# A change to a kernel

A Trainium2 kernel in raw Bass. Each change is traced through the code before it is run; then its result is given, and at the end why.

## The inputs

From the reference program:

~~~python
D_MODEL = 1024
BATCH = 1
SEQ = 512
DEPTH = 1
EPS = 1e-6
D_MIX = D_MODEL
GLA_HEADS = 4
GLA_DK = 64
GLA_DV = 128
GLA_WIDTH = GLA_HEADS * GLA_DV
GLA_QK_WIDTH = GLA_HEADS * GLA_DK
GLA_GATE_RANK = 16
GLA_GATE_NORMALIZER = 16.0
GLA_CHUNK = 64
SSD_HEADS = 8
SSD_HEAD_DIM = 64
SSD_WIDTH = SSD_HEADS * SSD_HEAD_DIM
SSD_GROUPS = 2
SSD_STATE = 64
SSD_CONV = 4
SSD_CHUNK = 128
SSD_BC_WIDTH = SSD_GROUPS * SSD_STATE
SSD_CONV_DIM = SSD_WIDTH + 2 * SSD_BC_WIDTH
IN_SIZES = (GLA_QK_WIDTH, GLA_QK_WIDTH, GLA_WIDTH, GLA_GATE_RANK, GLA_WIDTH,
            SSD_WIDTH, SSD_CONV_DIM, SSD_HEADS)
IN_TOTAL = (2 * GLA_QK_WIDTH + 2 * GLA_WIDTH + GLA_GATE_RANK
            + SSD_WIDTH + SSD_CONV_DIM + SSD_HEADS)
PEER_HEADS = 8
PEER_KEYS = 128
PEER_EXPERTS = PEER_KEYS * PEER_KEYS
PEER_TOPK = 16
PEER_DQ = 256
PEER_HALF = PEER_DQ // 2
PEER_BLOCK = 128
CHUNK = 64
D_CONV = 1024
CONV_WIDTH = 3
HEAD_DIM = 64
N_HEADS = 16
D_ATT = N_HEADS * HEAD_DIM
Q_BLOCK = 128
def setup_inputs(seed=0):
    out = dict(first_inputs(seed))
    for name, value in second_inputs(seed + 1).items():
        if name != "x":
            out[name + "_2"] = value
    return out
def setup_inputs(seed=0):
    import zlib
    import numpy as np
    out = dict(_drawn_inputs(seed))
    spreads = {}
    factors = {'conv_b_2': 4.179, 'norm_final_g_2': 2.887}
    for name, (base, spread) in spreads.items():
        noise = np.random.default_rng([zlib.crc32(name.encode()), seed]).standard_normal(out[name].shape)
        drawn = base * np.exp(spread * noise) if base else spread * noise
        out[name] = jnp.asarray(drawn.astype(out[name].dtype))
    for name, factor in factors.items():
        out[name] = (out[name] * factor).astype(out[name].dtype)
    return out
~~~

## The kernel

This version passes the check below. Parts that the changes do not touch are left out, as marked.

~~~python
from contextlib import ExitStack
import numpy as np
import concourse.bass as bass
from concourse import mybir
F32 = mybir.dt.float32
BF16 = mybir.dt.bfloat16
I32 = mybir.dt.int32
U32 = mybir.dt.uint32
ALU = mybir.AluOpType
ACT = mybir.ActivationFunctionType
AX_X = mybir.AxisListType.X
P = 128
T = 512
TB = T // P
D = 1024
KT = D // P
EPS = 1e-6
NEG = -1.0e30
LOWEST = -3.4e38
GH, GDK, GDV, GC = 4, 64, 128, 64
GQK, GW, GRANK = GH * GDK, GH * GDV, 16
NGC = T // GC
GATE_NORM = 16.0
SH, SP_, SG, SN, SCONV = 8, 64, 2, 64, 4
SJ = SH // SG
SW = SH * SP_
XBC = SW + 2 * SG * SN
PH, PK, PTOP = 8, 128, 16
PE_N = PK * PK
SLOTS = PH * PTOP
CONVW = 3
AH, ADH = 16, 64
EG, EPG, DE = 4, 8, 512
NE = EG * EPG
CAP = 64
PASSES = T // CAP
CW = 2048
RING = 4
AHEAD = 3
N_P1F = (2 * GQK + XBC) // P // 2
N_P1T = 3 * 2
N_WOUT = 4
N_QUERY = 2 * PH // 2
N_KEYS = 1
N_U = PK // 2
N_V = PK // 2
N_CONV = 3 * KT // 2
N_CO = KT
N_V2 = 4
N_QK = KT
N_AO = KT
N_WO2 = 4
N_MOE = NE * 6
MOE_RING = 6
C_P1F = 0
C_P1T = C_P1F + N_P1F
C_WOUT = C_P1T + N_P1T
C_QUERY = C_WOUT + N_WOUT
C_KEYS = C_QUERY + N_QUERY
C_U = C_KEYS + N_KEYS
C_V = C_U + N_U
C_CONV = C_V + N_V
C_CO = C_CONV + N_CONV
C_V2 = C_CO + N_CO
C_QK = C_V2 + N_V2
C_AO = C_QK + N_QK
C_WO2 = C_AO + N_AO
C_MOE = C_WO2 + N_WO2
N_CHUNKS = C_MOE + N_MOE
# ... lines 70 to 76 left out
N_COLS = _at
SM_IN, SM_F, SM_R = 40, 16, EG + NE
O_IN, O_F, O_R = 0, KT * SM_IN, KT * (SM_IN + SM_F)
N_SPLIT = KT * (SM_IN + SM_F + SM_R)
O_G2 = N_SPLIT
N_SMALL = N_SPLIT + GQK
DT0 = 32
def MOE_GATE(e):
    return C_MOE + (0 if e == 0 else 4 + (e - 1) * 6)
def MOE_UP(e):
    return C_MOE + (2 if e == 0 else 4 + (e - 1) * 6 + 4)
def MOE_DOWN(e):
    return C_MOE + 4 + e * 6 + (2 if e < NE - 1 else 0)
def build_program(nc, w_all, x_in, cols_in, small_in, row_final, row_ffn2, row_final2, out):
    ctx = ExitStack()
    with ctx:
        def sb(name, shape, dt=F32):
            return ctx.enter_context(nc.sbuf_tensor(name, shape, dt))
        def sem(name):
            return ctx.enter_context(nc.semaphore(name))
# ... lines 97 to 121 left out
        ARENA = 19712
        arena = sb("arena", [P, ARENA])
        ps = ctx.enter_context(nc.psum_tensor("ps", [P, 8, 512], F32))
        def col(name, i=0, n=1):
            return cols[:, _cols[name] + i:_cols[name] + i + n]
        def view(at, *shape, dt=F32):
            n = int(np.prod(shape)) * (2 if dt == BF16 else 4) // 4
            assert at + n <= ARENA, (at, n)
            v = arena[:, at:at + n]
            if dt != F32:
                v = v.bitcast(dt)
            names = "abcd"[:len(shape)]
            return v.rearrange(f"p ({' '.join(names)}) -> p {' '.join(names)}",
                               **{c: s for c, s in zip(names, shape)}) if len(shape) > 1 else v
# ... lines 136 to 190 left out
        zero_b = sb("zero_b", [P, T], BF16)
        act_dram = nc.dram_tensor("act_dram", (N_U, P, 2 * T), F32, kind="Internal").ap()
        gate_dram = nc.dram_tensor("gate_dram", (8, P, PK, T // 8), F32, kind="Internal").ap()
# ... lines 194 to 217 left out
        x_g = view(4096, 2, 2, D, dt=BF16)
# ... lines 219 to 258 left out
        row_i = view(o, NE, dt=I32); o += NE
        idx = view(o, 2, dt=I32); o += 2
        x_dram = nc.dram_tensor("x_dram", (T, 2 * D), BF16, kind="Internal").ap()
        y_dram = nc.dram_tensor("y_dram", (PASSES * NE, CAP, D), F32, kind="Internal").ap()
# ... lines 263 to 298 left out
        s_done, s_out = sem("s_done"), sem("s_out")
# ... lines 300 to 306 left out
        pk_hi, pk_lo, x_st = sem("pk_hi"), sem("pk_lo"), sem("x_st")
# ... lines 308 to 310 left out
        xe_ld = [sem(f"xe_ld{p}") for p in range(2)]
        xe_tp, xe_hi, xe_lo = sem("xe_tp"), sem("xe_hi"), sem("xe_lo")
# ... lines 313 to 320 left out
        F_QUERY = F_P1 + 2 * N_P1F
        F_CONV = F_QUERY + 2 * N_QUERY
        F_CO = F_CONV + 2 * N_CONV
        F_QK = F_CO + 2 * N_CO
        F_AO = F_QK + 2 * N_QK
        G_P1, G_WOUT, G_V2, G_WO2 = 0, 3, 5, 7
        UNITS = [(h, qb) for h in range(AH) for qb in range(TB)]
# ... lines 328 to 342 left out
        PASS = N_MOE
        moe = lambda r, i, c: r * NE + 2 * i + c
        pairs_of = lambda r, i, c: r * (NE // 2) + i + c // 2
        def wait(eng, semaphore, count):
            if not isinstance(count, int) or count > 0:
                eng.wait_ge(semaphore, count)
        def every_expert(first, step, last):
            def one_pass(eng, r):
                first(r)
                with eng.Fori(0, (NE - 2) // 2) as i:
                    for c in (1, 2):
                        step(r, i, c)
                last(r)
            return one_pass
        def more_passes(eng, one_pass, gather=None):
            eng.wait_ge(rt_dest, 1)
            with eng.If(eng.value_load(n_rows_i[0:1, 0:1], min_val=0, max_val=T) > CAP):
                with eng.Fori(1, PASSES) as r:
                    one_pass(eng, r)
                if gather:
                    gather(PASSES)
            if gather:
                with eng.Else():
                    gather(1)
        block = ctx.enter_context(nc.Block())
        @block.sync
# ... lines 369 to 379 left out
            def one_pass(eng, r):
                for s in range(MOE_RING):
                    if s < RING:
                        sp.wait_ge(w_lo_done, C_MOE + r * PASS + (s + 1 - RING))
                    else:
                        sp.wait_ge(w_lo_done, C_MOE + r * PASS + (s + 1 - MOE_RING))
                        sp.wait_ge(rt_mm, 1)
                    sp.dma_start(moe_st[s], w_all[C_MOE + s]).then_inc(moe_ld[s], 16)
                with sp.Fori(1, PASS // MOE_RING) as i:
                    for s in range(MOE_RING):
                        sp.wait_ge(w_lo_done, C_MOE + r * PASS + i * MOE_RING + (s + 1 - MOE_RING))
                        sp.dma_start(moe_st[s], w_all[C_MOE + i * MOE_RING + s]).then_inc(moe_ld[s], 16)
# ... lines 392 to 398 left out
        def _(pool):
# ... lines 400 to 415 left out
            pool.wait_ge(const_step, 2)
            pool.tensor_scalar(tri_neg[:, :], tri_le[:, :], -1.0, None, ALU.mult)
            pool.iota(iota_i[:, :], [[1, P]], base=0, channel_multiplier=0)
            pool.iota(tok_i[:, :], [[P, TB]], base=0, channel_multiplier=1)
            pool.memset(zero_b[:, :], 0.0)
            pool.tensor_copy(neg_gt_b[:, :], neg_gt[:, :])
            pool.tensor_copy(ident_b[:, :], ident[:, :]).then_inc(const_step, 1)
            pool.wait_ge(const_step, 3)
            pool.tensor_copy(iota_f[:, :], iota_i[:, :])
            pool.tensor_copy(tok_f[:, :], tok_i[:, :])
            pool.tensor_copy(iota_b[:, :], iota_i[:, :]).then_inc(const_done, 1)
            for r in range(2):
                pool.dma_start(first_st[:, r, 0, :], cols_in[:, 0:4]).then_inc(u_stored[r], 16)
                pool.dma_start(first_st[:, r, 1, :], cols_in[:, 0:4]).then_inc(g_stored[r], 16)
                pool.dma_start(first_st[:, r, 2, :], cols_in[:, 0:4]).then_inc(y_stored[r], 16)
            def store_activations(i, c):
                pool.wait_ge(u_out, 16 * i + 2 * c + 4)
                pool.dma_start(act_dram[i * 8 + c], u_st[:, c % 2, :, :].rearrange("p j t -> p (j t)")).then_inc(u_stored[c % 2], 16)
            with pool.Fori(0, 4) as i:
                for c in range(8):
                    store_activations(i, c)
            with pool.Fori(4, 8) as i:
                for c in range(8):
                    store_activations(i, c)
                    if c % 4 == 3:
                        b = c // 4
                        pool.wait_ge(g_out, 4 + 2 * (16 * (i - 4) + 8 * b + 8))
                        pool.dma_start(gate_dram[(i - 4) * 2 + b], g_st[:, b, :, :]).then_inc(g_stored[b], 16)
            for r in range(2):
                pool.wait_ge(u_stored[r], 16 * (N_U // 2 + 1))
                pool.wait_ge(g_stored[r], 16 * 5)
            with pool.Fori(0, N_V // 4) as i:
                for c in range(4):
                    pool.wait_ge(h_mul, i * 4 + c + 1)
                    pool.dma_start(ga_in[:, c % 2, :, :].rearrange("p j t -> p (j t)"), act_dram[i * 4 + c]).then_inc(ga_ld[c % 2], 16)
                    pairs = gate_dram.rearrange("g p (n j) t -> n p g (j t)", j=2)
                    pool.dma_start(g_in[:, c % 2, :, :, :].rearrange("p g j t -> p g (j t)"), pairs[i * 4 + c]).then_inc(g_ld[c % 2], 16)
            pool.dma_start(row[:, :], row_final.to_broadcast([P, D])).then_inc(row_ld, 16)
            pool.wait_ge(row_used, 1)
            pool.dma_start(row[:, :], row_ffn2.to_broadcast([P, D])).then_inc(row_ld, 16)
            for tb in range(TB):
                pool.wait_ge(pk_lo, tb + 1)
                pool.dma_start(x_dram[tb * P:(tb + 1) * P, :], pk[:, tb, :, :].rearrange("p a d -> p (a d)")).then_inc(x_st, 16)
            pool.wait_ge(row_used, 2)
            pool.dma_start(row[:, :], row_final2.to_broadcast([P, D])).then_inc(row_ld, 16)
            def gather(r, i, c, free=False):
                if not free:
                    pool.wait_ge(xe_tp, 2 * moe(r, i, c) + 2)
                pool.tensor_copy(idx[0:CAP, c % 2:c % 2 + 1], row_i[0:CAP, bass.ds(2 * i + c, 1)])
                pool.drain()
                pool.indirect_dma_start(x_g[0:CAP, c % 2, :, :].rearrange("p a d -> p (a d)"), None, x_dram,
                                        bass.IndirectOffsetOnAxis(ap=idx[0:CAP, c % 2:c % 2 + 1], axis=0)).then_inc(xe_ld[c % 2], 16)
            def store(r, i, c):
                pool.wait_ge(y_out, moe(r, i, c) + 2)
                pool.dma_start(y_dram[moe(r, i, c)], y_st[0:CAP, c % 2, :]).then_inc(y_stored[c % 2], 16)
            def first(r):
                pool.wait_ge(rt_row, r + 1)
                pool.wait_ge(x_st, 16 * TB)
                gather(r, 0, 0, free=True)
                gather(r, 0, 1, free=True)
            def step(r, i, c):
                gather(r, i, c + 1)
                store(r, i, c - 1)
            def last(r):
                store(r, 0, NE - 2)
                store(r, 0, NE - 1)
                for p in range(2):
                    pool.wait_ge(y_stored[p], 16 * (pairs_of(r, 0, NE) + 1))
            one_pass = every_expert(first, step, last)
            one_pass(pool, 0)
            def gather_outputs(passes):
                for tb in range(TB):
                    for s in range(2):
                        pool.indirect_dma_start(y_g[:, tb, s, :], None, y_dram[0:passes * NE].rearrange("q r d -> (q r) d"),
                                                bass.IndirectOffsetOnAxis(ap=to_y[:, s, tb:tb + 1], axis=0)).then_inc(yg_ld[tb], 16)
            more_passes(pool, one_pass, gather_outputs)
        @block.tensor
        def _(pe):
            def chunk(n):
                pe.wait_ge(w_lo_done, n + 1)
            def mm3(dst, l_hi, l_lo, r_hi, r_lo, start, stop):
                pe.matmul(dst, l_hi, r_hi, start=start, stop=False)
                pe.matmul(dst, l_hi, r_lo, start=False, stop=False)
                return pe.matmul(dst, l_lo, r_hi, start=False, stop=stop)
            def feature_tile(f, n, half, r_hi, r_lo, bank=None):
                chunk(n)
                if bank is None and f >= 4:
                    pe.wait_ge(ft_out, f - 3)
                dst = ps[:, 4 + f % 4 if bank is None else bank, :]
                for kt in range(KT):
                    w = slice(half * D + kt * P, half * D + (kt + 1) * P)
                    last = mm3(dst, w_hi[:, n % RING, w], w_lo[:, n % RING, w], r_hi[:, kt, :], r_lo[:, kt, :],
                               kt == 0, kt == KT - 1)
                last.then_inc(ft_done, 1)
            def token_tiles(n, bank, l_hi, l_lo):
                for part in range(2):
                    chunk(n + part)
                    for tb in range(TB):
# ... lines 514 to 524 left out
            def transpose_rows(use):
                for kt in range(KT):
                    g = KT * use + kt
                    if g >= 2:
                        pe.wait_ge(tp_lo, g - 1)
                    for tb in range(TB):
                        if kt == 0:
                            pe.wait_ge(xn_done, TB * use + tb + 1)
                        last = pe.transpose(ps[:, g % 2, tb * P:(tb + 1) * P], xn[:, tb, kt * P:(kt + 1) * P], ident[:, :])
                    last.then_inc(tp_done, 1)
# ... lines 535 to 551 left out
            for j in range(2):
                pe.matmul(ps[:, 4 + j, :], small[0:GRANK, O_G2 + j * P:O_G2 + (j + 1) * P], sm[0:GRANK, :],
                          start=True, stop=True).then_inc(gate_mm, 1)
            pe.wait_ge(dt_done, 1)
            for tb in range(TB):
# ... lines 557 to 561 left out
            for s, tri in enumerate((tri_le, tri_gt, ones)):
                last = pe.matmul(ps[:, 6, s * TB * SH:(s + 1) * TB * SH].rearrange("p (t h) -> p t h", t=TB), tri[:, :], dta[:, :, 1, :], start=True, stop=True)
            last.then_inc(cum_mm, 1)
            pe.wait_ge(cum_exp, 1)
# ... lines 566 to 570 left out
            for hh in range(2):
                for c in range(NGC):
                    for j in range(2):
                        rows, t0 = slice(hh * GDK, (hh + 1) * GDK), c * GC
                        last = pe.matmul(ps[(c % 2) * GC:(c % 2 + 1) * GC, 4 + hh, ((c // 2) * 2 + j) * GC:((c // 2) * 2 + j + 1) * GC],
                                         qk[rows, 2 + j, t0:t0 + GC], qk[rows, j, t0:t0 + GC], start=True, stop=True)
                last.then_inc(gla_att, 1)
            pe.wait_ge(gla_ktc, 2)
            pe.wait_ge(tok_out, 3 * TB)
            for j in range(2):
                for c in range(NGC):
                    rows = slice((c % 2) * GC, (c % 2 + 1) * GC)
                    for hh in range(2):
                        h = 2 * j + hh
                        last = pe.matmul(ps[hh * GDK:(hh + 1) * GDK, j * 2 + c % 2, (c // 2) * GDV:(c // 2 + 1) * GDV],
                                         k_endT[rows, j, c // 2, hh * GDK:(hh + 1) * GDK],
                                         vT[rows, c // 2, h * GDV:(h + 1) * GDV], start=True, stop=True)
                last.then_inc(gla_st, 1)
            pe.wait_ge(gla_attc, 2)
            pe.wait_ge(gla_S, 1)
            for tb in range(TB):
# ... lines 592 to 594 left out
                for par in range(2):
                    rows, c = slice(par * GC, (par + 1) * GC), 2 * tb + par
                    for h in range(GH):
                        j, hh = h // 2, h % 2
                        pe.matmul(ps[rows, b, h * GDV:(h + 1) * GDV], att_s[rows, hh, 2 * tb + j, :],
                                  vT[rows, tb, h * GDV:(h + 1) * GDV], start=True, stop=True)
                        dk = slice(hh * GDK, (hh + 1) * GDK)
                        last = pe.matmul(ps[rows, b + 1 + hh, j * GDV:(j + 1) * GDV], qk[dk, j, c * GC:(c + 1) * GC],
                                         s_gla[dk, j, c, :], start=True, stop=True)
                last.then_inc(gla_o, 1)
            pe.wait_ge(silu_done, 6)
# ... lines 606 to 614 left out
            for tb in range(TB):
# ... lines 616 to 618 left out
                for g in range(SG):
                    for jj in range(SJ):
                        a_col = dta[:, tb, 1, g * SJ + jj:g * SJ + jj + 1].to_broadcast([P, P])
                        dst = ps[:, g, jj * P:(jj + 1) * P]
                        pe.matmul(dst, a_col, tri_le[:, :], start=True, stop=False)
                        pe.matmul(dst, tri_neg[:, :], a_col, start=False, stop=False)
                        pe.matmul(dst, ident_b[:, :], neg_gt_b[:, :], start=False, stop=True)
                    n = slice(g * SN, (g + 1) * SN)
                    pe.matmul(ps[:, 2 + g, 0:P], xc[n, 4, t0], xc[n, 5, t0], start=True, stop=True).then_inc(ssd_mm, 1)
                pe.wait_ge(xd_done, tb + 1)
                if tb >= 1:
# ... lines 630 to 655 left out
            def expert_tile(i, c, t):
                n = C_U + 8 * i + c
                if t == 0:
                    chunk(n)
                pe.wait_ge(u_out, 16 * i + 2 * c + t + 1)
                for kt in range(KT):
                    w = slice(t * D + kt * P, t * D + (kt + 1) * P)
                    last = mm3(ps[:, t, :], w_hi[:, c % RING, w], w_lo[:, c % RING, w], a_hi[:, kt, :], a_lo[:, kt, :],
                               kt == 0, kt == KT - 1)
                last.then_inc(u_done, 1)
            pe.wait_ge(ft_out, F_QUERY + 2 * N_QUERY)
            pe.drain().then_inc(u_done, 2)
            with pe.Fori(0, 4) as i:
                for c in range(8):
                    pe.wait_ge(s_out, 8 * i + c + 1)
                    for half in range(2):
                        q = 2 * c + half
                        rows = bass.ts(i, P)
                        last = mm3(ps[:, 2 + c % 2, half * PK:(half + 1) * PK], q_hi[:, q, rows], q_lo[:, q, rows],
                                   keys_hi[:, q, :], keys_lo[:, q, :], True, True)
                    last.then_inc(s_done, 1)
                    for t in range(2):
                        expert_tile(i, c, t)
# ... lines 679 to 715 left out
            for b in range(8):
                pe.matmul(ps[:, b, :], zero_b[:, 0:P], zero_b[:, :], start=False, stop=True).then_inc(peer_done, 1)
            transpose_rows(3)
            pe.wait_ge(tp_lo, 4 * KT)
# ... lines 720 to 735 left out
            def project_heads(j):
                if j:
                    pe.wait_ge(qk_out, 2 * j)
                feature_tile(F_QK + 2 * j, C_QK + j, 0, a_hi, a_lo, bank=6)
                feature_tile(F_QK + 2 * j + 1, C_QK + j, 1, a_hi, a_lo, bank=7)
# ... lines 741 to 743 left out
            for u in range(len(UNITS) + 2):
                if u < len(UNITS):
# ... lines 746 to 753 left out
                    pe.matmul(dst, head_b[:, h:h + 1].to_broadcast([P, P]), cum_b[:, 0:n], start=False, stop=False)
                    pe.matmul(ps[:, u % 2, qb * P:n], neg_gt_b[:, :], ident_b[:, :], start=False, stop=True).then_inc(at_s, 1)
                    if (hh, qb) == (0, 2) and j + 1 < AH // 2:
                        project_heads(j + 1)
# ... lines 758 to 802 left out
            last.then_inc(rt_all, 1)
            pe.drain().then_inc(xe_tp, 4)
            pe.drain().then_inc(moe_mm, RING)
            def expert_rows(r, i, c):
                pe.wait_ge(xe_ld[c % 2], 16 * (pairs_of(r, i, c) + 1))
                wait(pe, xe_hi, moe(r, i, c))
                wait(pe, xe_lo, moe(r, i, c))
                for a in range(2):
                    for kt in range(KT):
                        last = pe.matmul(ps[:, 6 + a, kt * CAP:(kt + 1) * CAP], x_g[0:CAP, c % 2, a, kt * P:(kt + 1) * P],
                                         ident_b[0:CAP, 0:CAP], start=True, stop=True)
                    last.then_inc(xe_tp, 1)
            def expert_in(r, i, c, k, bank):
                for part in range(2):
                    chunk(C_MOE + r * PASS + 12 * i + (k + part))
                    for j in range(4):
                        kt, w = part * 4 + j, slice(j * DE, (j + 1) * DE)
                        last = mm3(ps[0:CAP, bank, :], xeT[:, c % 2, 0, kt, :], xeT[:, c % 2, 1, kt, :],
                                   w_hi[:, (k + part) % RING, w], w_lo[:, (k + part) % RING, w], kt == 0, kt == KT - 1)
                    last.then_inc(moe_mm, 1)
            def expert_gate(r, i, c):
                wait(pe, sil_done, moe(r, i, c))
                pe.wait_ge(xe_hi, moe(r, i, c) + 1)
                pe.wait_ge(xe_lo, moe(r, i, c) + 1)
                expert_in(r, i, c, 6 * c - 2 if c else 0, 0)
            def expert_up(r, i, c):
                wait(pe, hid_mul, moe(r, i, c))
                expert_in(r, i, c, 6 * c + 2, 1)
            def expert_hidden(r, i, c):
                pe.wait_ge(hid_lo, moe(r, i, c) + 1)
                for a in range(2):
                    for f in range(DE // P):
                        n = a * (DE // P) + f
                        last = pe.matmul(ps[:, 4, n * CAP:(n + 1) * CAP], hid_b[0:CAP, a, f * P:(f + 1) * P], ident_b[0:CAP, 0:CAP],
                                         start=True, stop=True)
                last.then_inc(hid_tp, 1)
            def expert_down(r, i, c, k):
                pe.wait_ge(hid_c, moe(r, i, c) + 1)
                pe.wait_ge(y_out, moe(r, i, c) + 1)
                for part in range(2):
                    chunk(C_MOE + r * PASS + 12 * i + (k + part))
                    for half in range(2):
                        for j in range(2):
                            f, w = part * 2 + j, slice(j * D + half * 512, j * D + (half + 1) * 512)
                            last = mm3(ps[0:CAP, 2 + half, :], hidT[:, 0, f, :], hidT[:, 1, f, :],
                                       w_hi[:, (k + part) % RING, w], w_lo[:, (k + part) % RING, w], f == 0, f == DE // P - 1)
                    last.then_inc(moe_mm, 1)
            def first(r):
                pe.wait_ge(rt_tok, r + 1)
                for n in range(2 * TB):
                    last = pe.matmul(ps[0:CAP, 5, 0:NE], row_one[:, n // TB, n % TB, :], tok_e[:, n // TB, n % TB, :], start=n == 0, stop=n == 2 * TB - 1)
                last.then_inc(rt_sum, 1)
                expert_rows(r, 0, 0)
                expert_rows(r, 0, 1)
                expert_gate(r, 0, 0)
                expert_up(r, 0, 0)
            def step(r, i, c, more=True):
                expert_gate(r, i, c)
                expert_hidden(r, i, c - 1)
                if more:
                    expert_rows(r, i, c + 1)
                expert_down(r, i, c - 1, 6 * c)
                expert_up(r, i, c)
            def last(r):
                step(r, 0, NE - 1, more=False)
                expert_hidden(r, 0, NE - 1)
                expert_down(r, 0, NE - 1, 6 * NE - 2)
# ... lines 870 to 873 left out
        def _(act):
            split = [0]
            def hi(n, dst=None):
                act.wait_ge(w_ld[n % RING], 16 * (n // RING + 1))
                if n >= RING:
                    act.wait_ge(*used(n - RING))
                dst = w_hi[:, n % RING, :] if n != C_KEYS else keys_hi.rearrange("p q k -> p (q k)")
                act.activation(dst, w_st[:, n % RING, :], ACT.Copy).then_inc(w_hi_done, 1)
            def ahead(n):
                while split[0] <= min(n + AHEAD, C_MOE - 1):
                    hi(split[0])
                    split[0] += 1
            def norm(use):
                for tb in range(TB):
                    if use:
                        act.wait_ge(res_done, TB * (use - 1) + tb + 1)
                    else:
                        act.wait_ge(x_ld, 16 * TB)
                    act.activation(xn[:, tb, :], res[:, tb, :], ACT.Square, accum_out=ss[:, tb:tb + 1])
                act.drain()
                act.activation(sd[:, 0:TB], ss[:, 0:TB], ACT.Sqrt, scale=1.0 / D, bias=eps[:, :]).then_inc(sd_done, 1)
            def transposed(use, weight, dst=a_hi):
                for kt in range(KT):
                    act.wait_ge(tp_done, KT * use + kt + 1)
                    act.activation(dst[:, kt, :], ps[:, kt % 2, :], ACT.Copy, scale=weight(kt)).then_inc(tp_hi, 1)
# ... lines 899 to 996 left out
            def hi_in_loop(c, arrived, done, count):
                s = (c + AHEAD) % RING
                act.wait_ge(w_ld[s], arrived)
                act.wait_ge(done, count)
                act.activation(w_hi[:, s, :], w_st[:, s, :], ACT.Copy).then_inc(w_hi_done, 1)
            def gelu_tile(i, c, t):
                if t == 0:
                    act.wait_ge(u_stored[c % 2], 16 * (4 * i + c // 2 + 1))
                act.wait_ge(u_done, 16 * i + 2 * c + t + 3)
                act.activation(u_st[:, c % 2, t, :], ps[:, t, :], ACT.Gelu).then_inc(u_out, 1)
# ... lines 1007 to 1044 left out
            def conv_hi(j):
                act.wait_ge(cv_mul, j + 1)
                act.activation(c_hi[:, j, :], cv_s[:, j % 2, :], ACT.Copy).then_inc(cv_hi, 1)
# ... lines 1048 to 1071 left out
            def copy_heads(j):
                ahead(C_QK + j)
                act.wait_ge(ft_done, F_QK + 2 * j + 1)
                if j >= 2:
                    act.wait_ge(at_s, 8 * (j - 1))
                for hh in range(2):
                    rows = slice(hh * ADH, (hh + 1) * ADH)
                    last = act.activation(q_z[rows, j % 2, hh, :], ps[rows, 6, :], ACT.Copy, scale=ADH ** -0.5)
                last.then_inc(qk_out, 1)
                act.wait_ge(ft_done, F_QK + 2 * j + 2)
                act.activation(k_s[:, j % 2, :], ps[:, 7, :], ACT.Copy).then_inc(qk_out, 1)
# ... lines 1083 to 1097 left out
            def mix_high(j):
                act.wait_ge(mix_done, j + 1)
                act.activation(m_split[:, j, 0, :], mix_s[:, j % 2, :], ACT.Copy).then_inc(mix_hi, 1)
# ... lines 1101 to 1120 left out
            def hi_of(r, i, k):
                s = k % RING
                act.wait_ge(moe_ld[k % MOE_RING], 16 * (r * (PASS // MOE_RING) + 2 * i + (k // MOE_RING + 1)))
                act.wait_ge(moe_mm, r * PASS + 12 * i + (k + 1))
                act.activation(w_hi[:, s, :], moe_st[k % MOE_RING], ACT.Copy).then_inc(w_hi_done, 1)
            def rows_hi(r, i, c):
                act.wait_ge(xe_tp, 2 * moe(r, i, c) + 5)
                act.activation(xeT[:, c % 2, 0, :, :].rearrange("p k t -> p (k t)"), ps[:, 6, 0:KT * CAP], ACT.Copy).then_inc(xe_hi, 1)
            def silu(r, i, c, k):
                wait(act, hid_mul, moe(r, i, c))
                act.wait_ge(moe_mm, r * PASS + 12 * i + (k + 2 + RING))
                act.activation(sil[0:CAP, :], ps[0:CAP, 0, :], ACT.Silu).then_inc(sil_done, 1)
            def hidden_hi(r, i, c):
                act.wait_ge(hid_mul, moe(r, i, c) + 1)
                act.activation(hid_b[0:CAP, 0, :], hid_f[0:CAP, :], ACT.Copy).then_inc(hid_hi, 1)
            def hidden_copy(r, i, c):
                act.wait_ge(hid_tp, moe(r, i, c) + 1)
                act.activation(hidT.rearrange("p a f t -> p (a f t)"), ps[:, 4, 0:2 * DE // P * CAP], ACT.Copy).then_inc(hid_c, 1)
            def outputs(r, i, c, k):
                act.wait_ge(moe_mm, r * PASS + 12 * i + (k + 2 + RING))
                act.wait_ge(y_stored[c % 2], 16 * (pairs_of(r, i, c) + 1))
                act.activation(y_st[0:CAP, c % 2, :].rearrange("p (b n) -> p b n", b=2), ps[0:CAP, 2:4, :], ACT.Copy).then_inc(y_out, 1)
            def first(r):
                for k in range(AHEAD):
                    hi_of(r, 0, k)
                rows_hi(r, 0, 0)
                rows_hi(r, 0, 1)
                hi_of(r, 0, 3)
                hi_of(r, 0, 4)
                silu(r, 0, 0, 0)
                hi_of(r, 0, 5)
                hi_of(r, 0, 6)
            def step(r, i, c, more=True):
                k = 6 * c - 2
                hidden_hi(r, i, c - 1)
                hi_of(r, i, k + 3)
                hi_of(r, i, k + 4)
                hidden_copy(r, i, c - 1)
                silu(r, i, c, k)
                if more:
                    rows_hi(r, i, c + 1)
                hi_of(r, i, k + 5)
                hi_of(r, i, k + 6)
                outputs(r, i, c - 1, k + 2)
                hi_of(r, i, k + 7)
                if more:
                    hi_of(r, i, k + 8)
            def last(r):
                step(r, 0, NE - 1, more=False)
                hidden_hi(r, 0, NE - 1)
                hidden_copy(r, 0, NE - 1)
                outputs(r, 0, NE - 1, PASS - 2)
# ... lines 1173 to 1181 left out
        def _(dve):
            split = [0]
            def lo(n):
                dve.wait_ge(w_hi_done, n + 1)
                lo_n, hi_n = w_lo[:, n % RING, :], w_hi[:, n % RING, :]
                if n == C_KEYS:
                    lo_n, hi_n = (v.rearrange("p q k -> p (q k)") for v in (keys_lo, keys_hi))
                dve.tensor_tensor(lo_n, w_st[:, n % RING, :], hi_n, ALU.subtract).then_inc(w_lo_done, 1)
            def ahead(n):
                while split[0] <= min(n + AHEAD, C_MOE - 1):
                    lo(split[0])
                    split[0] += 1
            def normalise(use):
                dve.wait_ge(sd_done, use + 1)
                dve.reciprocal(rstd[:, 0:TB], sd[:, 0:TB])
                dve.drain()
                for tb in range(TB):
                    dve.tensor_scalar(xn[:, tb, :], res[:, tb, :], rstd[:, tb:tb + 1], None, ALU.mult).then_inc(xn_done, 1)
            def transposed(use, weight, dst_hi=a_hi, dst_lo=a_lo):
                for kt in range(KT):
                    dve.wait_ge(tp_hi, KT * use + kt + 1)
                    dve.scalar_tensor_tensor(dst_lo[:, kt, :], ps[:, kt % 2, :], weight(kt), dst_hi[:, kt, :],
                                             ALU.mult, ALU.subtract).then_inc(tp_lo, 1)
# ... lines 1205 to 1230 left out
            dve.wait_ge(sm_out, 1)
            dve.tensor_scalar(dtm[d, 0, :], sm[d, :], col("dt_b")[d, :], None, ALU.add).then_inc(dt_x, 1)
            for j in range(2):
                dve.wait_ge(gate_mm, j + 1)
                dve.tensor_scalar(g_cum[:, j, :], ps[:, 4 + j, :], col("gla_b", j), None, ALU.add).then_inc(gate_x, 1)
            dve.drain()
            for j in range(2):
                dve.tensor_scalar(lg[:, j, :], g_cum[:, j, :], 0.0, 1.0 / GATE_NORM, ALU.min, ALU.mult)
            dve.wait_ge(dt_ln, 1)
            dve.scalar_tensor_tensor(dtm[d, 2, :], dtm[d, 0, :], 0.0, dtm[d, 1, :], ALU.max, ALU.add)
            dve.drain()
            dve.tensor_scalar(dtm[d, 3, :], dtm[d, 2, :], ea[d, 0:1], -1.0, ALU.mult, ALU.mult).then_inc(dt_done, 1)
# ... lines 1243 to 1316 left out
                dve.drain()
                dve.tensor_tensor(y_t[:, 1, :], y_t[:, 1, :], y_t[:, 0, :], ALU.add)
                dve.drain()
                dve.tensor_tensor(y_t[:, 1, :], y_t[:, 1, :], ps[:, 5, :], ALU.add).then_inc(ssd_yd, 1)
                dve.drain()
                dve.tensor_tensor(xn[:, tb, GW:], y_t[:, 1, :], xn[:, tb, GW:], ALU.mult).then_inc(ssd_yc, 1)
                dve.drain()
            dve.wait_ge(ssd_sd, 1)
            dve.reciprocal(rstd[:, 0:TB * SG], sd[:, 0:TB * SG])
            dve.drain()
            for tb in range(TB):
                gs = xn[:, tb, GW:].rearrange("p (g n) -> p g n", g=SG)
                dve.tensor_tensor(gs, gs, rstd[:, tb * SG:(tb + 1) * SG].unsqueeze(2).to_broadcast([P, SG, SJ * SP_]), ALU.mult).then_inc(xn_done, 1)
            transposed(1, lambda kt: col("gla_norm") if kt < 4 else col("ssd_norm", kt - 4))
            for g in range(2):
                ahead(C_WOUT + 2 * g)
                ahead(C_WOUT + 2 * g + 1)
                for tb in range(TB):
                    dve.wait_ge(tok_done, TB * (G_WOUT + g) + tb + 1)
                    s = slice(g * 512, (g + 1) * 512)
                    last = dve.tensor_tensor(res[:, tb, s], res[:, tb, s], ps[:, 4 - 4 * g + tb, :], ALU.add)
                    if g == 1:
                        last.then_inc(res_done, 1)
            normalise(1)
            transposed(2, lambda kt: col("norm_ffn", kt))
            for m in range(2 * N_QUERY):
                ahead(C_QUERY + m // 2)
                dve.wait_ge(q_hi_done, m + 1)
                dve.tensor_tensor(q_lo[:, m, :], ps[:, 4 + (F_QUERY + m) % 4, :], q_hi[:, m, :], ALU.subtract).then_inc(ft_out, 1)
            ahead(C_KEYS)
            dve.drain().then_inc(s_out, 2)
            def lo_in_loop(c, n):
                s = (c + AHEAD) % RING
                dve.wait_ge(w_hi_done, n + 1)
                dve.tensor_tensor(w_lo[:, s, :], w_st[:, s, :], w_hi[:, s, :], ALU.subtract).then_inc(w_lo_done, 1)
            def best_keys(i, h):
                s_ps = ps[:, 2 + h % 2, 0:2 * PK].rearrange("p (a k) -> p a k", a=2)
                for a in range(2):
                    dve.max(top_v[:, a, 0:8], s_ps[:, a, :])
                dve.drain()
                for a in range(2):
                    dve.max_index(top_i[:, a, 0:8], top_v[:, a, 0:8], s_ps[:, a, :])
                    last = dve.match_replace(s_cut[:, a, :], top_v[:, a, 0:8], s_ps[:, a, :], LOWEST)
                last.then_inc(s_out, 1)
                dve.drain()
                for a in range(2):
                    dve.max(top_v[:, a, 8:16], s_cut[:, a, :])
                dve.drain()
                for a in range(2):
                    dve.max_index(top_i[:, a, 8:16], top_v[:, a, 8:16], s_cut[:, a, :])
                square = [P, PTOP, PTOP]
                dve.tensor_tensor(cand, top_v[:, 0, :].unsqueeze(2).to_broadcast(square), top_v[:, 1, :].unsqueeze(1).to_broadcast(square), ALU.add)
                dve.drain()
                flat, flat_cut = cand.rearrange("p a b -> p (a b)"), cand_cut.rearrange("p a b -> p (a b)")
                dve.max(best_v[:, 0:8], flat)
                dve.drain()
                dve.max_index(best_p[:, 0:8], best_v[:, 0:8], flat)
                dve.match_replace(flat_cut, best_v[:, 0:8], flat, LOWEST)
                dve.drain()
                dve.max(best_v[:, 8:16], flat_cut)
                dve.drain()
                dve.max_index(best_p[:, 8:16], best_v[:, 8:16], flat_cut)
                dve.drain()
                dve.tensor_scalar(best_k[:, 0, :], best_p, 4, None, ALU.logical_shift_right)
                dve.tensor_scalar(best_k[:, 1, :], best_p, PTOP - 1, None, ALU.bitwise_and)
                at = slice(h * PTOP, (h + 1) * PTOP)
                dve.tensor_copy(score.rearrange("p (t s) -> p t s", t=TB)[:, i, at], best_v)
                dve.drain()
                for a in range(2):
                    dve.tensor_tensor(pick[:, a, :, :], best_k[:, a, :].unsqueeze(2).to_broadcast(square),
                                      iota_f[:, 0:PTOP].unsqueeze(1).to_broadcast(square), ALU.is_equal)
                dve.drain()
                for a in range(2):
                    dve.tensor_tensor(pick[:, a, :, :], pick[:, a, :, :], top_i[:, a, :].unsqueeze(1).to_broadcast(square), ALU.mult)
                dve.drain()
                for a, key in enumerate((key1, key2)):
                    dve.tensor_reduce(key.rearrange("p (t s) -> p t s", t=TB)[:, i, at], pick[:, a, :, :], AX_X, ALU.add)
            with dve.Fori(0, 4) as i:
                for c in range(8):
                    dve.wait_ge(s_done, 8 * i + c + 1)
                    lo_in_loop(c, C_U + 8 * i + c + AHEAD)
                    best_keys(i, c)
            dve.drain()
            by_head = lambda v: v.rearrange("p (h s) -> p h s", s=PTOP)
            whole = [P, TB * PH, PTOP]
            dve.tensor_tensor(by_head(gate_t), by_head(score), by_head(score)[:, :, 0:1].to_broadcast(whole), ALU.subtract).then_inc(soft_x, 1)
            dve.wait_ge(soft_e, 1)
            dve.tensor_reduce(soft[:, 0, :], by_head(gate_t), AX_X, ALU.add)
            dve.drain()
            dve.reciprocal(soft[:, 1, :], soft[:, 0, :])
            dve.drain()
            dve.tensor_tensor(by_head(score), by_head(gate_t), soft[:, 1, :].unsqueeze(2).to_broadcast(whole), ALU.mult).then_inc(soft_done, 1)
            dve.wait_ge(slot_tp, 1)
            dve.tensor_copy(slot_T[:, 0, :], ps[:, 4, :])
            dve.tensor_copy(slot_T[:, 1, :], ps[:, 5, :])
            dve.tensor_copy(g_b16, ps[:, 6, :])
            dve.drain()
            dve.tensor_copy(slot_T[:, 2, :], g_b16)
            dve.tensor_tensor(slot_T[:, 3, :], ps[:, 6, :], g_b16, ALU.subtract).then_inc(slot_done, 1)
            dve.drain()
            with dve.Fori(4, 8) as i:
                for c in range(8):
                    if c % 4 == 0:
                        first = (i - 4) * P + (c // 4) * 64
                        dve.drain()
                        dve.tensor_copy(c_slot, slot_T[:, :, bass.ds(first, 64)])
                        dve.drain()
                    for t in range(2):
                        if t == 1:
                            lo_in_loop(c, C_U + 8 * i + c + AHEAD)
                        at = 2 * c + t
                        dve.wait_ge(g_done, 2 * (16 * (i - 4) + at) + 2)
                        toks = slice((at % 8) * 8, (at % 8) * 8 + 8)
                        dve.tensor_tensor(oh_b[:, at % 2, :, :], iota_b[:, :].unsqueeze(1).to_broadcast([P, 8, PK]),
                                          c_slot[:, 1, toks].unsqueeze(2).to_broadcast([P, 8, PK]), ALU.is_equal)
                        for r in range(8):
# ... lines 1433 to 1471 left out
            dve.wait_ge(f_mm, 1)
            dve.tensor_scalar(f_x[0:AH, :], ps[0:AH, 2, :], col("b_forget")[0:AH, :], None, ALU.add).then_inc(f_xs, 1)
            dve.wait_ge(f_ln, 1)
            dve.scalar_tensor_tensor(f_x[0:AH, :], f_x[0:AH, :], 0.0, f_e[0:AH, :], ALU.min, ALU.subtract)
# ... lines 1476 to 1488 left out
            def conv_low(j):
                dve.wait_ge(cv_hi, j + 1)
                dve.tensor_tensor(c_lo[:, j, :], cv_s[:, j % 2, :], c_hi[:, j, :], ALU.subtract).then_inc(cv_lo, 1)
# ... lines 1492 to 1516 left out
            for u in range(len(UNITS) + 2):
                if u < len(UNITS):
# ... lines 1519 to 1522 left out
                    if u >= 2:
                        dve.wait_ge(at_p, u - 1)
                    dve.tensor_reduce(n_max[:, u % 2:u % 2 + 1], ps[:, u % 2, 0:(qb + 1) * P], AX_X, ALU.max, negate=True).then_inc(at_max, 1)
                if 1 <= u <= len(UNITS):
                    v = u - 1
# ... lines 1528 to 1532 left out
                if u >= 2:
# ... lines 1534 to 1537 left out
                    dve.wait_ge(at_o, v + 1)
                    last = dve.tensor_scalar(xn[:, qb, h * ADH:(h + 1) * ADH], ps[:, 4 + v % 2, 0:ADH], r_inv[:, v % 2:v % 2 + 1], None, ALU.mult)
                    last.then_inc(at_out, 1)
            dve.drain().then_inc(xn_done, TB)
            transposed(4, lambda kt: 1.0, c_hi, c_lo)
            def mix_low(j):
                dve.wait_ge(mix_hi, j + 1)
                dve.tensor_tensor(m_split[:, j, 1, :], mix_s[:, j % 2, :], m_split[:, j, 0, :], ALU.subtract).then_inc(mix_lo, 1)
# ... lines 1546 to 1575 left out
            def rows_of_pass(r):
                if not isinstance(r, int):
                    dve.tensor_scalar(now, now, 1.0, None, ALU.add)
                    dve.drain()
                for s in range(2):
                    dve.scalar_tensor_tensor(tok_now[:, s, :], blk_f[:, 0, s, :], now, tok_f[:, :], ALU.is_equal, ALU.mult)
                dve.drain()
                dve.tensor_tensor(tok_e.rearrange("p s t e -> p (s t) e"), e_one.rearrange("p s t e -> p (s t) e"),
                                  tok_now.rearrange("p s t -> p (s t)").unsqueeze(2).to_broadcast([P, 2 * TB, NE]), ALU.mult).then_inc(rt_tok, 1)
# ... lines 1585 to 1656 left out
            def lo_of(r, i, k):
                s = k % RING
                dve.wait_ge(w_hi_done, r * PASS + 12 * i + (C_MOE + k + 1))
                dve.tensor_tensor(w_lo[:, s, :], moe_st[k % MOE_RING], w_hi[:, s, :], ALU.subtract).then_inc(w_lo_done, 1)
            def rows_lo(r, i, c):
                dve.wait_ge(xe_tp, 2 * moe(r, i, c) + 6)
                dve.tensor_copy(xeT[:, c % 2, 1, :, :].rearrange("p k t -> p (k t)"), ps[:, 7, 0:KT * CAP]).then_inc(xe_lo, 1)
            def hidden(r, i, c, k):
                dve.wait_ge(sil_done, moe(r, i, c) + 1)
                dve.wait_ge(moe_mm, r * PASS + 12 * i + (k + 2 + RING))
                dve.tensor_tensor(hid_f[0:CAP, :], sil[0:CAP, :], ps[0:CAP, 1, :], ALU.mult).then_inc(hid_mul, 1)
            def hidden_lo(r, i, c):
                dve.wait_ge(hid_hi, moe(r, i, c) + 1)
                dve.tensor_tensor(hid_b[0:CAP, 1, :], hid_f[0:CAP, :], hid_b[0:CAP, 0, :], ALU.subtract).then_inc(hid_lo, 1)
            def first(r):
                if not isinstance(r, int):
                    rows_of_pass(r)
                dve.wait_ge(rt_sum, r + 1)
                dve.tensor_copy(row_i[0:CAP, :], ps[0:CAP, 5, 0:NE]).then_inc(rt_row, 1)
                for k in range(AHEAD):
                    lo_of(r, 0, k)
                rows_lo(r, 0, 0)
                rows_lo(r, 0, 1)
                for k in range(AHEAD, 7):
                    lo_of(r, 0, k)
            def step(r, i, c, more=True):
                k = 6 * c - 2
                hidden(r, i, c - 1, k - 2)
                lo_of(r, i, k + 3)
                hidden_lo(r, i, c - 1)
                lo_of(r, i, k + 4)
                if more:
                    rows_lo(r, i, c + 1)
                for n in range(5, 9 if more else 8):
                    lo_of(r, i, k + n)
            def last(r):
                step(r, 0, NE - 1, more=False)
                hidden(r, 0, NE - 1, PASS - 4)
                hidden_lo(r, 0, NE - 1)
# ... lines 1696 to 1698 left out
            def finish(tb):
                dve.wait_ge(end_sd, tb + 1)
                dve.reciprocal(rstd[:, tb:tb + 1], sd[:, tb:tb + 1])
                dve.drain()
                dve.scalar_tensor_tensor(xn[:, tb, :], res[:, tb, :], rstd[:, tb:tb + 1], row[:, :], ALU.mult, ALU.mult).then_inc(end_done, 1)
# ... lines 1704 to 1714 left out
def _features(w):
    n = w.shape[1] // P
    return w.reshape(KT, P, n, P).transpose(2, 1, 0, 3).reshape(n, P, D)
def _pairs(tiles):
    n = tiles.shape[0] // 2
    return tiles.reshape(n, 2, P, -1).transpose(0, 2, 1, 3).reshape(n, P, CW)
def _tokens(w):
    n, k = w.shape[1] // 512, w.shape[0] // 512
    return w.reshape(k, 4, P, n, 512).transpose(3, 0, 2, 1, 4).reshape(n * k, P, CW)
def _column(v):
    return v.reshape(-1, P).T
def _rows(v, at=0):
    out = np.zeros((P, 1), np.float32)
    out[at:at + v.shape[0], 0] = v
    return out
# ... lines 1730 to 1735 left out
    def put(at, n, chunks):
        assert chunks.shape == (n, P, CW), (at, n, chunks.shape)
        w[at:at + n] = chunks
# ... lines 1739 to 1746 left out
    cb, cc, cu, q2, k2, v2, fl, gc, ga = np.split(a["w_in_2"], np.cumsum(sizes)[:-1], axis=1)
# ... lines 1748 to 1781 left out
def kernel(**inputs):
    import concourse.bacc as bacc
    from concourse.bass_utils import run_bass_kernel_spmd
    arrays = lay_out({k: np.asarray(v) for k, v in inputs.items()})
    nc = bacc.Bacc("TRN2", target_bir_lowering=False, num_devices=1)
    args = [nc.dram_tensor("in_" + k, v.shape, mybir.dt.from_np(v.dtype), kind="ExternalInput").ap() for k, v in arrays.items()]
    out = nc.dram_tensor("out", (T, D), F32, kind="ExternalOutput").ap()
    build_program(nc, *args, out)
    r = run_bass_kernel_spmd(nc, [{"in_" + k: v for k, v in arrays.items()}], core_ids=[0])
    return r.results[0]["out"].reshape(1, T, D)
~~~

## The check

Each version is built for the chip and then run in the instruction-level simulator with its race detector on. The run must end, and the outputs must be finite and agree with the reference within bounds. A version can fail by a data race, a semaphore race, a deadlock, NaN or inf, wrong values, a read of memory that it has not written, or a refusal by the build. The simulator fills memory that was never written with NaN and refuses most reads of bytes that still belong to an earlier tile. The race detector takes semaphore waits and drains, with what follows from them, as order. Queue order serves between TensorE's matmuls and transposes, except in the row-tile case below; on another engine it does not order a compute instruction's write after an earlier compute instruction's read, whatever the distance. It also counts as data races, when nothing orders them, two engines on one PSUM bank and 32-partition quadrant, reads included; two matmuls from different row tiles of one tiling mode into one bank and quadrant; and two Pool instructions in which different Q7 cores both read or both write the same 16 partitions, the cores being counted from each operand's start partition. A wait on an engine's compute instruction covers its earlier compute instructions. Most reads of SBUF or PSUM bytes last written under another tensor's name are refused, padding included.

## Change 1, to the kernel above

~~~diff
--- before.py
+++ after.py
@@ -458,23 +458,26 @@
                 pool.dma_start(x_dram[tb * P:(tb + 1) * P, :], pk[:, tb, :, :].rearrange("p a d -> p (a d)")).then_inc(x_st, 16)
             pool.wait_ge(row_used, 2)
             pool.dma_start(row[:, :], row_final2.to_broadcast([P, D])).then_inc(row_ld, 16)
-            def gather(r, i, c, free=False):
-                if not free:
-                    pool.wait_ge(xe_tp, 2 * moe(r, i, c) + 2)
+            pool.wait_ge(x_st, 16 * TB)
+            def gather(p):
+                pool.drain()
+                pool.indirect_dma_start(x_g[0:CAP, p, :, :].rearrange("p a d -> p (a d)"), None, x_dram,
+                                        bass.IndirectOffsetOnAxis(ap=idx[0:CAP, p:p + 1], axis=0)).then_inc(xe_ld[p], 16)
+            def gather_next(r, i, c):
+                pool.wait_ge(xe_tp, 2 * moe(r, i, c) + 2)
                 pool.tensor_copy(idx[0:CAP, c % 2:c % 2 + 1], row_i[0:CAP, bass.ds(2 * i + c, 1)])
-                pool.drain()
-                pool.indirect_dma_start(x_g[0:CAP, c % 2, :, :].rearrange("p a d -> p (a d)"), None, x_dram,
-                                        bass.IndirectOffsetOnAxis(ap=idx[0:CAP, c % 2:c % 2 + 1], axis=0)).then_inc(xe_ld[c % 2], 16)
+                gather(c % 2)
             def store(r, i, c):
                 pool.wait_ge(y_out, moe(r, i, c) + 2)
                 pool.dma_start(y_dram[moe(r, i, c)], y_st[0:CAP, c % 2, :]).then_inc(y_stored[c % 2], 16)
+            pool.wait_ge(x_st, 16 * TB)
             def first(r):
                 pool.wait_ge(rt_row, r + 1)
-                pool.wait_ge(x_st, 16 * TB)
-                gather(r, 0, 0, free=True)
-                gather(r, 0, 1, free=True)
+                pool.tensor_tensor(idx[0:CAP, 0:2], row_i[0:CAP, 0:2], row_i[0:CAP, 0:2], ALU.max)
+                gather(0)
+                gather(1)
             def step(r, i, c):
-                gather(r, i, c + 1)
+                gather_next(r, i, c + 1)
                 store(r, i, c - 1)
             def last(r):
                 store(r, 0, NE - 2)
@@ -1350,6 +1353,7 @@
                 dve.wait_ge(w_hi_done, n + 1)
                 dve.tensor_tensor(w_lo[:, s, :], w_st[:, s, :], w_hi[:, s, :], ALU.subtract).then_inc(w_lo_done, 1)
             def best_keys(i, h):
+                dve.wait_ge(s_done, 8 * i + h + 1)
                 s_ps = ps[:, 2 + h % 2, 0:2 * PK].rearrange("p (a k) -> p a k", a=2)
                 for a in range(2):
                     dve.max(top_v[:, a, 0:8], s_ps[:, a, :])
@@ -1393,7 +1397,6 @@
                     dve.tensor_reduce(key.rearrange("p (t s) -> p t s", t=TB)[:, i, at], pick[:, a, :, :], AX_X, ALU.add)
             with dve.Fori(0, 4) as i:
                 for c in range(8):
-                    dve.wait_ge(s_done, 8 * i + c + 1)
                     lo_in_loop(c, C_U + 8 * i + c + AHEAD)
                     best_keys(i, c)
             dve.drain()
~~~

### Trace

1. The hunks, in order.
   - Pool, x_st: `pool.wait_ge(x_st, 16 * TB)` leaves `first(r)` and now stands twice ahead of the passes.
   - Pool, gather: the old function splits into `gather(p)` (drain and indirect DMA into `x_g[0:CAP, p]`, +16 on `xe_ld[p]`) and `gather_next` (xe_tp wait, then `idx` copy).
   - Pool, `first(r)`: two one-column copies become one `pool.tensor_tensor(idx[0:CAP, 0:2], row_i[0:CAP, 0:2], row_i[0:CAP, 0:2], ALU.max)`.
   - DVE: the wait on `s_done` moves from before `lo_in_loop` into `best_keys`, with h = c. PSUM banks 2 and 3 and the `w_lo` slots are involved.

2. Does x_dram still land before any gather? The four stores each carry `.then_inc(x_st, 16)`, so 16 * TB = 64 is the full count. Nothing printed increments x_st again. The Trainium skill's DMA page says that only the full increment means all data landed, and 64 is reachable only with all four stores complete. Both waits precede pass 0 and the Fori over r = 1..7. No printed line rewrites x_dram later, so the once-only wait covers every pass. The second copy is redundant: the value stays 64. Pool blocks on its own earlier DMAs, which depend on `pk_lo` waits already passed, so no cycle arises.

3. Is idx written before each indirect DMA reads it? In `first(0)`: wait rt_row >= 1, the tensor_tensor writes columns 0 and 1, `gather(0)` drains and issues, and `gather(1)` drains and issues. Both columns precede the first drain. In `gather_next` the copy precedes the call, whose first line is the drain. The order holds in both places.

4. Can an idx column be overwritten while a DMA still reads it? xe_tp starts at 4 through `pe.drain().then_inc(xe_tp, 4)`, and each `expert_rows` adds 2.
   - First trip, c = 2 (from step c = 1): the wait is 2*2 + 2 = 6, so `expert_rows(0,0)` is done. That waited `xe_ld[0]` >= 16, so column 0 and `x_g[:, 0]` are free.
   - c = 3: the wait is 8, met after `expert_rows` of expert 1, so column 1 is free.
   - Middle, c = 16: the wait is 34 = 4 + 2*15, so experts 0..14 are done, among them expert 14, the last user of column 0.
   - Last, c = 31: the wait is 64 = 4 + 2*30, so experts 0..29 are done.
   The conditions are those of the old `free=False` path.

5. The new two-column write at the start of pass 1 has no xe_tp wait. Columns 0 and 1 were last read by the DMAs for experts 30 and 31. Pool waits rt_row >= 2. DVE raises it after rt_sum >= 2, which PE raises in its `first(1)`, after `expert_rows` of all 32 experts had waited both `xe_ld` semaphores. Those loads are complete and x_g has been read, so writing both columns together is ordered.

6. What of row_i? DVE writes it with `dve.tensor_copy(row_i[0:CAP, :], ...)` and then raises rt_row, which precedes the Pool read. Its rewrite in pass 1 follows rt_sum >= 2. Pool's reads were followed by a drain, then a DMA, then xe_ld, then PE, so the rewrite is ordered after them too. All 32 columns of the 64 rows are written, so columns 0:2 hold data under the arena's name.

7. Is the new operand legal? Inputs and output are SBUF int32 with 64 partitions from partition 0, so PSUM is not touched and the Q7 cores match between neighbouring instructions. The start bytes are element-aligned. The Trainium skill's GPSIMD page says ordinary elementwise work runs in fp32, exact integer add being a special case. Token rows are below 512, so max(v, v) returns v exactly either way. The page does not list max over int32 as allowed or refused; it does name add/mul/max as elementwise work that Pool can do, though slower. A build refusal thus remains a residual risk. The argument order matches `dve.tensor_tensor(out, a, b, op)`.

8. DVE: what did the removed order carry? The old wait for 8i + c + 1 stood before `lo_in_loop`, which writes `w_lo[:, (c + 3) % 4]`. C_U = 5 + 6 + 4 + 8 + 1 = 24, a multiple of 4, so chunk 24 + 8i + c + 3 reuses the slot of chunk 24 + 8i + c - 1. PE reads that slot in `expert_tile(i, c - 1, t)`. The old s_done increment came after those matmuls in PE order, so it protected w_lo. Does anything protect it now?

9. `lo_in_loop` still waits `w_hi_done` >= n + 1. ScalarE raises that in `hi_in_loop` with the instruction that overwrites w_hi in the same slot, after `act.wait_ge(done, count)`. The calls supplying `done` are left out. What the wait must cover is visible: w_hi of chunk c - 1 is read up to kt = 7 of t = 1, and the next matmul in `mm3` is the final w_lo read. PE raises u_done only on that last matmul, and s_done later still. The skill's tensor page says matmuls complete in program order. Any PE increment that frees w_hi therefore frees w_lo, and the order reaches DVE through w_hi_done. The linear `lo(n)` rests on the same chain.

10. Numbers: at i = 0, c = 0, n = 27 and the slot is 3. Chunk 23 is the keys chunk and went to `keys_lo`, so the last w_lo user is query chunk 19. DVE had already waited all sixteen `q_hi_done` counts, which follow those tiles. At c = 1, chunk 28 takes slot 0 after chunk 24. At i = 3, c = 7, chunk 58 takes slot 2 after chunk 54. DVE's own earlier write to each slot is separated by the drains in `best_keys`, and at i = 0, c = 0 by the `dve.drain()` ahead of the loop.

11. Does the score read keep its guard? The wait is now the first line of `best_keys`, with the same value 8i + h + 1 (1 at first, 32 at last), ahead of the first `dve.max` on bank 2 + h % 2. PE's refill of the bank still waits s_out, raised on the final read. DVE's two consecutive waits merely swap order. PE's scores for c do not need chunk c + 3, and ScalarE's w_hi for it needs at most PE work through chunk c - 1 or scores c, none of which waits on `best_keys(c)`. No deadlock appears.

12. Same-engine hazards around the moved wait: `top_v`, `top_i` and `pick` are separated by the existing drains.

13. Weighing: the riskiest new access is the early w_lo write, closed by `dve.wait_ge(w_hi_done, n + 1)` behind ScalarE's wait on PE. Next is the two-column idx write in later passes, closed by `pool.wait_ge(rt_row, r + 1)`. The remaining doubt is the build's view of an int32 max on Pool. The forecast is that it passes.

Verdict before the run: it passes the check (chance of passing: 66 in 100).

### Result

The version was refused by the build.

~~~text
AssertionError: tensor_tensor on nc.gpsimd: max on dt.int32 tiles is rejected by neuron-cc (NCC_EBIR039 "Integer operation max with dtype int32 not supported on Pool engine"): the neuron-cc build used here keeps 32-bit integer compares, max and min on the Vector engine by policy (the compiler back end's canOpExecuteOnPool), not for want of a Pool datapath; use nc.vector.tensor_tensor, and revisit this check if neuron-cc changes that policy
  line 398, in build_program: @block.gpsimd
  line 488, in _: one_pass(pool, 0)
  line 351, in one_pass: first(r)
  line 476, in first: pool.tensor_tensor(idx[0:CAP, 0:2], row_i[0:CAP, 0:2], row_i[0:CAP, 0:2], ALU.max)
~~~

## Trying a fix

The build refuses `max` on `dt.int32` tiles issued from `nc.gpsimd`. Step 7 left this open as a residual risk. The call is the change's `pool.tensor_tensor(idx[0:CAP, 0:2], row_i[0:CAP, 0:2], row_i[0:CAP, 0:2], ALU.max)` in `first`, reached from `one_pass(pool, 0)`. `row_i` is a view with `dt=I32`, and max(v, v) only moves v. To keep the change's merged write on Pool, the repair has to fill both `idx` columns in one Pool instruction before `gather(0)` drains, without an integer comparison. `pool.tensor_copy`, which `gather_next` already uses between these two tensors, does so. Moving the max to the Vector engine would need a new semaphore ahead of both gathers. No other printed Pool line takes max, min or a compare on int32.

~~~diff
--- before.py
+++ after.py
@@ -474,5 +474,5 @@
             def first(r):
                 pool.wait_ge(rt_row, r + 1)
-                pool.tensor_tensor(idx[0:CAP, 0:2], row_i[0:CAP, 0:2], row_i[0:CAP, 0:2], ALU.max)
+                pool.tensor_copy(idx[0:CAP, 0:2], row_i[0:CAP, 0:2])
                 gather(0)
                 gather(1)
~~~

The copy keeps the operands' partitions, columns and dtype, and the kernel before the change made the same move in two one-column copies, so the refusal should go. The drain in `gather(0)` still orders the write before both DMAs, and `rt_row` still orders it in later passes. The remaining risk is a race that the refusal hid, chiefly the early `w_lo` write, whose guard rests on left-out calls of `hi_in_loop`; it looks small. Chance of passing: 91 in 100.

The patched version passed the check.

The run confirms that `pool.tensor_copy` removes the refusal; the patched version was not run on a chip. The patch cures the fault for the check and gives up only the arithmetic form: one instruction still fills both columns. "Would need a new semaphore" is false: in `first`, DVE could write `idx` after `row_i` and raise `rt_row` then. The doubt about `w_lo` rests on left-out calls; no run tested that hunk alone.

## Why change 1 failed

The message itself gives the deciding rule: by policy of the neuron-cc build used here, 32-bit integer compares, max and min stay on the Vector engine, so the same instruction is refused on Pool although its datapath could run it. Before the change, Pool moved these int32 indices only with `pool.tensor_copy`, which compares nothing, so the rule was never met.

On a chip. The build refuses this version, so no program exists and nothing reaches a chip.

The trace in hindsight. Step 7 went wrong in its weighing. It leaned on the page's general line on elementwise add/mul/max, which compares engines for speed and is no statement of what the build accepts, and left a refusal as a residual risk. Its value argument, that max(v, v) returns v, bears on the result and not on legality. The `dt=I32` declarations and `ALU.max` on `pool` were printed, and the GPSIMD page singles out add as the exact 32-bit integer case. That should have given the doubt more weight. Step 13 named this doubt as remaining and still forecast a pass.

Step 9 could not read the `done` argument, whose values are left out, and argued from what that wait must cover. The moved `s_done` wait stands in the patched version, which passed, so that run found no fault there.

To carry over. When a copy on Pool is replaced by an arithmetic instruction, check the operation together with the dtype: the build used here refuses `tensor_tensor` with 32-bit integer compares, max and min on Pool, while an int32 `tensor_copy` is accepted and moves the same values.
